# A change to a kernel

A Trainium2 kernel in raw Bass. Each change is traced through the code before it is run; then its result is given, and at the end why.

## The inputs

From the reference program:

~~~python
D_MODEL = 2048
BATCH = 1
SEQ = 256
DEPTH = 1
D_MIX = D_MODEL
HG_DK = 128
HG_DV = 128
HG_WIDTH = D_MIX // 2
HG_HEADS = HG_WIDTH // HG_DV
HG_QK = HG_HEADS * HG_DK
GDN_DK = 128
GDN_DV = 128
GDN_WIDTH = D_MIX - HG_WIDTH
GDN_HEADS = GDN_WIDTH // GDN_DV
GDN_QK = GDN_HEADS * GDN_DK
CONV_K = 4
CHUNK = 64
D_FF = 4 * D_MODEL
N_MOD = 6
EPS = 1e-6
HG_COLS = 2 * HG_QK + 2 * HG_WIDTH
GDN_CONV_CH = 2 * GDN_QK + GDN_WIDTH
GDN_COLS = GDN_CONV_CH + GDN_WIDTH + 2 * GDN_HEADS
IN_COLS = HG_COLS + GDN_COLS
HEAD_DIM = 64
Q_BLOCK = 128
RMS_EPS = 1e-6
MASK_VALUE = -1e30
ALIBI_MAX_EXP = 8.0
FOX_HEADS = 7
NSA_HEADS = 8
NSA_KV_GROUPS = 2
NSA_CMP_LEN = 32
NSA_CMP_STRIDE = 16
NSA_SEL_BLOCK = 64
NSA_TOP_N = 16
NSA_WINDOW = 512
NSA_FORCE_SCORE = 1e4
DIL_CONFIGS = ((128, 1), (512, 4), (2048, 16))
DIL_HEADS_PER_GROUP = 3
DIL_HEADS = DIL_HEADS_PER_GROUP * len(DIL_CONFIGS)
DIFF_HEADS = 4
DIFF_QK_DIM = 64
DIFF_V_DIM = 2 * DIFF_QK_DIM
NSA_KV = NSA_KV_GROUPS * HEAD_DIM
def setup_inputs(seed=0):
    out = dict(first_inputs(seed))
    for name, value in second_inputs(seed + 1).items():
        if name != "x":
            out[name + "_2"] = value
    return out
def setup_inputs(seed=0):
    import zlib
    import numpy as np
    out = dict(_drawn_inputs(seed))
    spreads = {}
    factors = {'post_mix_norm': 3.46,
     'pre_ffn_norm': 3.545,
     'post_ffn_norm': 3.823,
     'hg_norm': 4.441,
     'gdn_norm': 5.573,
     'ada_b_2': 2.953,
     'norm_mix_g_2': 8.0,
     'norm_ffn_g_2': 8.0,
     'fox_f_bias_2': 40.287,
     'nsa_cmp_pos_2': 7.829,
     'diff_lambda_2': 6.421,
     'diff_subln_g_2': 49.244,
     'final_norm_g_2': 21.22}
    for name, (base, spread) in spreads.items():
        noise = np.random.default_rng([zlib.crc32(name.encode()), seed]).standard_normal(out[name].shape)
        drawn = base * np.exp(spread * noise) if base else spread * noise
        out[name] = __import__('jax').numpy.asarray(drawn.astype(out[name].dtype))
    for name, factor in factors.items():
        out[name] = (out[name] * factor).astype(out[name].dtype)
    return out
~~~

## The kernel

This version passes the check below. Parts that the changes do not touch are left out, as marked.

~~~python
from contextlib import ExitStack
import numpy as np
import concourse.bass as bass
from concourse import mybir
ALU = mybir.AluOpType
ACT = mybir.ActivationFunctionType
AX = mybir.AxisListType
F32 = mybir.dt.float32
F32R = mybir.dt.float32r
I32 = mybir.dt.int32
P = 128
SEQ = 256
# ... lines 13 to 19 left out
KG = 4
# ... lines 21 to 31 left out
C_PREMIX, C_POSTMIX, C_PREFFN, C_POSTFFN = (VEC_AT["norms"] + 16 * n for n in range(4))
# ... lines 33 to 37 left out
class Chain:
    def __init__(self, sem):
        self.sem, self.n = sem, 0
    def mark(self, ins):
        self.n += 1
        ins.then_inc(self.sem, 1)
        return self.n
    def link(self, eng, ins):
        eng.wait_ge(self.sem, self.mark(ins))
# ... lines 47 to 53 left out
        self.source, self.unit, self.turns, self.first = source, unit, turns, first
# ... lines 55 to 63 left out
def refill(sp, core, stream, i, q):
# ... lines 65 to 70 left out
    else:
        sp.wait_ge(core.used, i * stream.unit + (stream.first + q - RING + 1))
# ... lines 73 to 111 left out
def add_bias(nc, core, which, chunk, chunks, bank=ADA_BANK):
    at, n = NT * chunk, NT * chunks
# ... lines 114 to 125 left out
class Ada:
    def __init__(self, ctx, nc, core, parts, turns, slots=ASLOTS, ring=None, acc=None, folded=True, rows=None):
        self.slots, self.landed, self.folded = slots, core.ada_landed[slots], folded
        self.nc, self.core, self.turns = nc, core, turns
# ... lines 130 to 150 left out
        _, which, chunk0, stride = self.parts[c]
        at, first = next((at, first) for of, first, _, at in self.groups if of == which)
        return i * stride + (at + chunk0 - first)
    def load(self, queue, i, q):
        w, _, chunk0, stride = self.parts[q // AGROUPS]
# ... lines 156 to 172 left out
        nc, core, n = self.nc, self.core, self.per_turn
# ... lines 174 to 207 left out
    def sum_part(self, pe, i, c, bank=ADA_BANK):
        nc, core = self.nc, self.core
        _, which, chunk0, stride = self.parts[c]
# ... lines 211 to 220 left out
        nc, core, chunks = self.nc, self.core, self.turns * self.per_turn
        pe.wait_ge(core.ada_sums_ready, self.chunks0 + chunks)
        for which, first, n, at in self.groups:
            ins = fold_rows(nc, core, ADA_BANK, ada_column(which, first), self.rows[:, at:at + n, :])
        ins.then_inc(core.ada_sums_taken, chunks)
    def add_biases(self, dve):
        dve.wait_ge(self.core.ada_sums_taken, self.chunks0 + self.turns * self.per_turn + 1)
# ... lines 228 to 231 left out
        for _, which, chunk0, stride in self.parts:
# ... lines 233 to 242 left out
        kt = KG * kg + k
# ... lines 244 to 250 left out
    at, sums = NT * chunk, NT * PE_CHUNKS.index(chunk)
# ... lines 252 to 267 left out
def phase_setup(nc, core, t, ada):
# ... lines 269 to 273 left out
    with ExitStack() as ctx:
        x_in, vec_in, c_in, small_in, ones_done, ident_done, vec_t, c_t, x_t, x_free, made = (
            ctx.enter_context(nc.semaphore(n)) for n in
# ... lines 277 to 279 left out
        block = ctx.enter_context(nc.Block())
        @block.sync
        def _(sp):
            rows = lambda a, r: a.rearrange("l n -> (l n)").rearrange("(r p) -> r p", p=P)
            sp.dma_start(c_rows[0:KT], rows(t["c"], KT)).then_inc(c_in, 16)
            sp.dma_start(c_rows[KT:2 * KT], rows(t["c_2"], KT)).then_inc(c_in, 16)
            sp.dma_start(x_rows, t["x"][0].rearrange("(t p) f -> p t f", p=P)).then_inc(x_in, 16)
            for n in range(4):
                ada.load(sp, 0, n)
            prefetch(sp, core, pe_stream)
            for n in range(4, FIRST_ASLOTS):
                ada.load(sp, 0, n)
            loads, groups = len(DVE_CHUNKS) * AGROUPS, pe_stream.groups
            rest = loads - FIRST_ASLOTS - LAST_LOADS
            for g in range(RING, groups):
                refill(sp, core, pe_stream, g // pe_stream.unit, g % pe_stream.unit)
                at = g - RING
                for n in range(rest * at // (groups - RING), rest * (at + 1) // (groups - RING)):
                    ada.load_when_free(sp, 0, FIRST_ASLOTS + n)
            prefetch(sp, core, core.streams["in_1"])
            for n in range(loads - LAST_LOADS, loads):
                ada.load_when_free(sp, 0, n)
        @block.gpsimd
        def _(pool):
            nc.gpsimd.memset(core.ident[:], 0.0).then_inc(core.pool.sem, 1)
            core.pool.n += 1
            pool.wait_ge(core.pool.sem, core.pool.n)
            nc.gpsimd.affine_select(out=core.ident[:], in_=core.ident[:], compare_op=ALU.not_equal, fill=1.0,
                                    base=0, pattern=[[-1, P]], channel_multiplier=1).then_inc(ident_done, 1)
            nc.gpsimd.memset(core.ones[:], 1.0).then_inc(ones_done, 1)
            pool.wait_ge(ones_done, 1)
            core.pool.link(pool, nc.gpsimd.memset(core.eps[:], EPS))
            core.pool.link(pool, nc.gpsimd.memset(core.one[:], 1.0))
            core.eps_made = core.pool.n
            core.pool.link(pool, nc.gpsimd.memset(core.fold[:], 0.0))
            for g in range(P // FOLD):
                core.pool.link(pool, nc.gpsimd.affine_select(
                    out=core.fold[:], in_=core.fold[:], compare_op=ALU.not_equal, fill=1.0, base=-FOLD * g,
                    pattern=[[-1, FOLD]], channel_multiplier=1))
            for n in range(len(LEVELS)):
                level_mask(nc, core, pool, core.up_mask, 0, n)
            core.pool.link(pool, nc.gpsimd.memset(core.pick[:], 0.0))
            core.pool.link(pool, nc.gpsimd.affine_select(
                out=core.pick[:], in_=core.pick[:], compare_op=ALU.not_equal, fill=1.0, base=0,
                pattern=[[-1, HH], [0, P]], channel_multiplier=1))
        @block.scalar
        def _(act):
# ... lines 327 to 363 left out
            act.wait_ge(core.pool.sem, core.eps_made)
# ... lines 365 to 368 left out
        @block.tensor
        def _(pe):
            pe.wait_ge(ident_done, 1)
            pe.wait_ge(c_in, 32)
            nc.tensor.transpose(core.ps[:, 5, 0:2 * KT], c_rows, core.ident[0:32, 0:32]).then_inc(c_t, 1)
            pe.wait_ge(x_in, 16)
            for j in range(KT // 2):
                if j >= 4:
                    pe.wait_ge(x_free, j - 3)
                for f in range(2):
                    for tt in range(TT):
                        ins = nc.tensor.transpose(core.ps[:, j % 4, (f * TT + tt) * P:(f * TT + tt + 1) * P],
                                                  x_rows[:, tt, (2 * j + f) * P:(2 * j + f + 1) * P], core.ident[:])
                ins.then_inc(x_t, 1)
            pe.wait_ge(vec_in, 16 * 16)
            for n, (name, rows) in enumerate(VEC_PARTS):
                ins = nc.tensor.transpose(core.ps[:, 4, VEC_AT[name]:VEC_AT[name] + rows],
                                          vec_rows[0:rows, n, :], core.ident[0:rows, 0:rows])
            ins.then_inc(vec_t, 1)
            pe.wait_ge(core.act.sem, 1)
            pe.wait_ge(ones_done, 1)
            for g in range(pe_stream.groups):
                ada_group(nc, core, pe, g)
                if g in SUM_BEHIND_GROUP:
                    c = SUM_BEHIND_GROUP.index(g)
                    ada.sum_part(pe, 0, c, SUM_BANKS[c])
                if g == 1:
                    for k in range(KT):
                        if k % 4 == 0:
                            pe.wait_ge(sq_ready, k // 4 + 1)
                        ins = nc.tensor.matmul(core.ps[:, SUMS_SETUP, 0:SEQ], core.ones[:], core.big[:, k, :],
                                               start=(k == 0), stop=(k == KT - 1))
                    ins.then_inc(sums_ready, 1)
        @block.vector
        def _(dve):
# ... lines 404 to 412 left out
            dve.wait_ge(core.act.sem, 1)
# ... lines 414 to 418 left out
            nc.vector.tensor_tensor(lb_tmp[:, 0, :], a, lb_tmp[:, 3, :], ALU.subtract).then_inc(made, 1)
            nc.vector.tensor_tensor(lb_tmp[:, 3, :], b, lb_tmp[:, 3, :], ALU.subtract).then_inc(made, 1)
            steps(KT, 2 * KT)
            dve.wait_ge(core.act.sem, 4)
# ... lines 423 to 444 left out
SUM_BEHIND_GROUP, SUM_BANKS = (2, 3, 5, 6, 7), (7, 7, 5, 5, 4)
SUMS_X = 4
SUMS_Y = 5
class Link:
    def __init__(self, sems, name, n, roots):
        self.name = name
        self.y_squared, self.y_summed, self.y_scaled, self.x_added, self.x_squared, self.x_summed, self.root, \
            self.x_scaled, self.squares_added = sems
        self.ys, self.sums, self.adds, self.roots, self.tiles = KT * n, n, 8 * n, roots, KT * n
WARM_BANK = 6
def keep_warm(nc, core, pe, products):
    for _ in range(products):
        nc.tensor.matmul(core.ps[:, WARM_BANK, 0:P], core.ident[:], core.ones[:], start=True, stop=True)
def sum_tiles(nc, core, pe, bank, squares, tiles):
    for k in tiles:
        ins = nc.tensor.matmul(core.ps[:, bank, 0:SEQ], core.ones[:], squares(k), start=(k == 0), stop=(k == KT - 1),
                               skip_group_check=True)
    return ins
class Additions:
    def __init__(self, nc, core, link, squares, ready, points, sum_point):
        self.nc, self.core, self.link, self.squares, self.ready = nc, core, link, squares, ready
# ... lines 466 to 484 left out
        self.nc, self.core, self.link = nc, core, link
# ... lines 486 to 517 left out
    def __init__(self, nc, core, link, at, square_points, sum_points, gained=None, points=None, sum_point=None):
        self.nc, self.core, self.link, self.at, self.gained = nc, core, link, at, gained
# ... lines 520 to 562 left out
class Entry:
    def __init__(self, nc, core, link, gain, which, shift, scale, x_squares, y_squares=None, y=None, y_gain=None,
                 y_gate=None):
        self.nc, self.core, self.link = nc, core, link
# ... lines 567 to 574 left out
    def sums(self, pe):
        link = self.link
        keep_warm(self.nc, self.core, pe, 8 if self.y is None else 14)
# ... lines 578 to 581 left out
        keep_warm(self.nc, self.core, pe, 14)
# ... lines 583 to 599 left out
        nc, core, v = self.nc, self.core, self.core.dve
# ... lines 601 to 612 left out
        nc, core, link, hT = self.nc, self.core, self.link, self.core.hT
# ... lines 614 to 642 left out
    def low(self, dve, k):
        dve.wait_ge(self.core.x_high, KT * self.x0 + k + 1)
        self.nc.vector.scalar_tensor_tensor(out=self.x[:, k, 1, :], in0=self.core.hT[:, k, :],
                                            scalar=self.shift_of(k), in1=self.x[:, k, 0, :].bitcast(F32),
                                            op0=ALU.add, op1=ALU.subtract).then_inc(self.core.x_low, 1)
def phase_split_product(nc, core, name, following, chunk_steps, ada=None, ada_turns=None, entry=None, leaving=None, late=None):
    st = core.streams[name]
# ... lines 650 to 652 left out
    per_chunk = st.unit // chunks
    tiles_per_turn = KG * st.unit
    wide = per_chunk > 4
    halves_of = lambda q: (q % 2, q // 2) if wide else (q // per_chunk, q % per_chunk)
    last_group = [st.unit - 2, st.unit - 1] if wide else [per_chunk - 1, 2 * per_chunk - 1]
    def place(q, k):
        c, group = halves_of(q)
# ... lines 660 to 665 stand in the diff
            "p (s k n) -> p s k n", s=ASLOTS, k=AK)
        ada = Ada(ctx, nc, core, ada, with_ada, ring=ring) if ada else None
        x = ctx.enter_context(nc.sbuf_tensor(f"h_parts_{g0}", [P, depth if wide else KT, 2, SEQ], F32R))
        w = ctx.enter_context(nc.sbuf_tensor(f"weight_parts_{g0}", [P, depth, 2, CW], F32R))
        if entry:
            entry.allocate(ctx, x, x0)
        block = ctx.enter_context(nc.Block())
        def loop(eng, first, end):
            if wide or st.turns == 2:
# ... lines 675 to 678 left out
        def x_slot(i, kt):
            return (i * (KG * st.unit // 2) + kt) % depth if wide else kt
        def row_tile(i, q, k):
            return i * tiles_per_turn + (KG * (g0 + q) + k)
        def acc(c, nt):
            return core.ps[:, 2 * c + nt // 2, (nt % 2) * SEQ:(nt % 2 + 1) * SEQ]
        def tile_done(eng, i, c, nt):
            if nt < 2:
                eng.wait_ge(core.tile_ready, i * chunks + (tr0 + c + 1))
            else:
                eng.wait_ge(core.parts_used, row_tile(i, last_group[c] + 1, 0))
# ... lines 690 to 697 left out
        @block.sync
        def _(sp):
            load_rest(sp, core, st)
            if following:
                prefetch(sp, core, core.streams[following])
        @block.scalar
        def _(act):
            def high_x(n):
                if not wide:
                    tiles = slice(4 * n, 4 * n + 4)
                    nc.scalar.activation(x[:, tiles, 0, :], core.hT[:, tiles, :], ACT.Copy).then_inc(core.x_high, 4)
            def high(i, q):
                fills = st.unit // RING
                act.wait_ge(core.landed[q % RING], i * (16 * fills) + 16 * ((st.first + q) // RING + 1))
                for k in range(0, KG, take):
                    c, kt = place(q, k)
                    held = (KG * q + k) % depth
                    if g0 or KG * q + k >= depth or not isinstance(i, int):
                        act.wait_ge(core.parts_used, row_tile(i, q, k) + (take - depth))
                    if wide and c == 0:
                        at = slice(x_slot(i, kt), x_slot(i, kt) + take)
                        nc.scalar.activation(x[:, at, 0, :], core.big[:, kt:kt + take, :], ACT.Copy)
                    nc.scalar.activation(w[:, held:held + take, 0, :], core.ring[:, q % RING, k:k + take, :], ACT.Copy
                                         ).then_inc(core.high_ready, take)
            def turn(i, first=1):
                for q in range(first, st.unit):
# ... lines 724 to 728 left out
            if entry:
                high(0, 0)
                entry.square_x(act)
                high(0, 1)
                entry.root_of_x(act)
                entry.high(act, 0)
                entry.high(act, 1)
                high(0, 2)
                entry.high(act, 2)
                high(0, 3)
                entry.high(act, 3)
# ... lines 740 to 761 left out
            for i in loop(act, 1 if entry or late else 0, st.turns - 1):
# ... lines 763 to 765 left out
            turn(st.turns - 1)
            if leaving:
                leaving.before_last_squares()
            if leaving and leaving.y_stays:
                for nt in range(NT):
                    tile_done(act, st.turns - 1, chunks - 1, nt)
                    leaving.square_last(nt, acc(chunks - 1, nt))
            else:
                empty_rest(act, "act", st.turns - 1)
            if leaving:
                leaving.root(act)
        @block.vector
        def _(dve):
            def low_x(n):
                if not wide:
                    tiles = slice(4 * n, 4 * n + 4)
                    dve.wait_ge(core.x_high, KT * x0 + 4 * (n + 1))
                    nc.vector.tensor_tensor(x[:, tiles, 1, :], core.hT[:, tiles, :], x[:, tiles, 0, :].bitcast(F32),
                                            ALU.subtract).then_inc(core.x_low, 4)
            def low(i, q, with_sums):
                for k in range(0, KG, take):
# ... lines 787 to 796 stand in the diff
                        ins.then_inc(core.used, 1)
                    else:
                        ins.then_inc(core.low_ready, 1 if take == 1 else KG - 1)
                    start = 4 if entry and isinstance(i, int) and i == 0 else 1
                    if with_sums and start <= q < st.unit - 1:
                        n, slots, at = (ada.per_turn * KT, KG * (st.unit - 1 - start) // take,
                                        (KG * (q - start) + k) // take)
                        for s in range(n * at // slots, n * (at + 1) // slots):
                            ada.step(dve, i, s)
            def turn(i, with_sums, first=1):
                for q in range(first, st.unit):
# ... lines 808 to 812 left out
            done, last = 0, st.turns - 1
            if entry:
                entry.factors(dve)
                entry.add_y(dve)
                low(0, 0, False)
                entry.invert(dve)
                for n in range(4):
                    entry.scale_and_low(dve, n)
# ... lines 821 to 847 left out
            turn(last, with_ada == st.turns)
# ... lines 849 to 853 left out
        @block.tensor
        def _(pe):
            def turn(i):
                for q in range(st.unit):
                    if leaving:
                        leaving.on_pe(pe, i, q)
                    for k in range(KG):
                        c, kt = place(q, k)
                        accs = [acc(c, nt) for nt in range(NT)]
                        first, last = kt == 0, kt == tiles_per_turn // 2 - 1
                        cols = [slice(nt * P, (nt + 1) * P) for nt in range(NT)]
                        held = (KG * q + k) % depth
                        xk = x[:, x_slot(i, kt)]
                        if entry:
                            if c == 0 and isinstance(i, int) and i == 0:
                                pe.wait_ge(core.x_low, KT * x0 + kt + 1)
                        elif not wide and c == 0 and k == 0:
                            pe.wait_ge(core.x_low, KT * x0 + 4 * (kt // 4 + 1))
                        pe.wait_ge(core.high_ready, row_tile(i, q, k) + 1)
                        for nt in range(NT):
                            if first and nt % 2 == 0:
# ... lines 875 to 880 stand in the diff
                            pe.wait_ge(core.used, i * st.unit + (st.first + q + 1))
                        for nt in range(NT):
                            nc.tensor.matmul(accs[nt], w[:, held, 0, cols[nt]], xk[:, 1, :], start=False, stop=False,
# ... lines 884 to 886 left out
                            if last and nt == 1:
                                ins.then_inc(core.tile_ready, 1)
                        ins.then_inc(core.parts_used, 1)
                    if late and i == 0 and q == 0:
                        late.sums(pe)
            done = 0
            if entry:
                entry.sums(pe)
                turn(0)
                done = 1
            for i in loop(pe, done, with_ada):
                turn(i)
            if ada:
                ada.sum_rows(pe)
            for i in loop(pe, max(with_ada, done), st.turns):
# ... lines 902 to 907 stand in the diff
                if ring is not None:
                    pool.wait_ge(core.x_low, KT * (x0 + 1))
                ada.first_loads(pool)
                ada.other_loads(pool)
    core.split_groups += st.groups
    core.split_phases += 0 if wide else 1
    core.tiles_ready_n += chunks * st.turns
    for c in range(chunks):
        core.claimed[c] += NT * st.turns
# ... lines 917 to 919 left out
        self.at, self.order = {}, []
# ... lines 921 to 930 left out
        before = self.at[name] - self.COUNT
# ... lines 932 to 938 left out
        self.banks, self.order, self.at = banks, [], {}
# ... lines 940 to 943 left out
        before = len(self.order) - len(self.banks)
# ... lines 945 to 948 left out
        self.at[name] = len(self.order)
# ... lines 950 to 978 left out
def phase_in_1(nc, core, w_ada, w_in):
    st = core.streams["in_1"]
    big, ps, hT = core.big, core.ps, core.hT
    TILES = KG * st.unit
    SLOTS = TILES * st.turns
    LAST = st.turns - 1
# ... lines 985 to 999 left out
    def place(k):
        return k // 2, k % 2, 2 * (k % 2) + k // 2
    with ExitStack() as ctx:
# ... lines 1003 to 1019 left out
        block = ctx.enter_context(nc.Block())
# ... lines 1021 to 1025 left out
        @block.sync
        def _(sp):
            for g in range(RING, st.groups):
                i, q = g // st.unit, g % st.unit
                refill(sp, core, st, i, q)
                for n in AFTER_REFILL.get(q, ()):
                    if 1 <= i + n // st.unit < st.turns:
                        ada.load_when_free(sp, i - 1 + n // st.unit, n % st.unit)
            prefetch(sp, core, core.streams["out_1"])
        @block.tensor
        def _(pe):
            def gates():
# ... lines 1038 to 1048 left out
                nc.tensor.matmul(ps[0:HH, bank, 0:SEQ], core.ident[0:2 * HH, HH:2 * HH], both_gates, start=True,
# ... lines 1050 to 1078 left out
            def values():
                for n in range(4):
# ... lines 1081 to 1084 left out
                    for j in range(4):
                        ins = nc.tensor.transpose(ps[:, bank, j * P:(j + 1) * P],
                                                  big[:, HI + 2 * n + j // 2, (j % 2) * P:(j % 2 + 1) * P],
                                                  core.ident[:])
# ... lines 1089 to 1106 left out
            def mean_squares():
                for n in range(4):
# ... lines 1109 to 1111 left out
                    nc.tensor.matmul(ps[:, bank, :], core.ones[:], X[:, 0, 512 * n:512 * n + 512], start=True,
                                     stop=True, skip_group_check=True).then_inc(for_heads.filled, 1)
            def key_squares():
                for n in range(8):
                    yield from pace.until(qk_fill_slots[n])
                    pe.wait_ge(s["qk_squared"], n // 4 + 1)
                    bank = for_heads.claim(pe, ("ssq", n), "act")
                    nc.tensor.matmul(ps[:, bank, :], core.ones[:], rooted(n // 4)[:, 512 * (n % 4):512 * (n % 4) + 512],
                                     start=True, stop=True, skip_group_check=True).then_inc(for_heads.filled, 1)
            pace = Pace([gates(), diagonal()] + [level(l) for l in range(NL)]
                        + [values(), key_squares(), outputs(), mean_squares()])
            for slot in range(SLOTS):
                i, q, k = slot // TILES, slot % TILES // KG, slot % KG
                c, row, part = place(k)
                kt = 2 * q + row
                if i == 0 and c == 0 and kt % 4 == 0:
                    pe.wait_ge(core.x_low, KT * x0 + kt + 4)
                pe.wait_ge(core.high_ready, slot + 1)
# ... lines 1130 to 1151 left out
        @block.gpsimd
        def _(pool):
            tapped = core.rs
            turn_ada.first_loads(pool)
            turn_ada.other_loads(pool)
            pool.wait_ge(core.x_low, KT * (x0 + 1))
            pool.wait_ge(for_heads.emptied["act"], for_heads.release_of("gates"))
            for part, first in ((0, 0), (1, 0), (2, HH)):
                if part == 1:
                    pool.wait_ge(s["conv_act"], 1)
                if part == 2:
                    pool.wait_ge(s["diff_ready"], NL)
                evicted(pool, GQ + part * HH)
                for j in range(HH):
                    src, to = big[:, GQ + part * HH + j, :], hT[:, first + j, :]
                    weight = lambda tap: core.cols[:, C_CONV + tap * 3 * HH + part * HH + j:
                                                   C_CONV + tap * 3 * HH + part * HH + j + 1]
                    nc.gpsimd.tensor_scalar(to, src, weight(3), None, ALU.mult)
                    for tap in (2, 1, 0):
                        back = 3 - tap
                        core.pool.link(pool, nc.gpsimd.tensor_scalar(tapped[:, back:SEQ], src[:, 0:SEQ - back],
                                                                     weight(tap), None, ALU.mult))
                        ins = nc.gpsimd.tensor_tensor(to[:, back:SEQ], to[:, back:SEQ], tapped[:, back:SEQ], ALU.add)
                        core.pool.link(pool, ins)
                pool.sem_inc(s["convolved"], 1)
        @block.scalar
        def _(act):
            def high_x(n):
                tiles = slice(4 * n, 4 * n + 4)
# ... lines 1181 to 1278 left out
            for slot in range(SLOTS):
# ... lines 1280 to 1285 left out
                nc.scalar.activation(w[:, k, 0, :], core.ring[:, g % RING, part, :], ACT.Copy
                                     ).then_inc(core.high_ready, 1)
# ... lines 1288 to 1296 left out
        def _(dve):
            v = core.dve
            def last_factors():
# ... lines 1300 to 1304 left out
                dve.wait_ge(v.sem, v.n)
# ... lines 1306 to 1309 left out
            def low_x(n):
                tiles = slice(4 * n, 4 * n + 4)
                dve.wait_ge(core.x_high, KT * x0 + 4 * (n + 1))
                nc.vector.tensor_tensor(x[:, tiles, 1, :], hT[:, tiles, :], x[:, tiles, 0, :].bitcast(F32),
                                        ALU.subtract).then_inc(core.x_low, 4)
# ... lines 1315 to 1347 left out
            def level(l):
# ... lines 1349 to 1363 left out
                else:
                    nc.vector.tensor_tensor(x1, b1, ref, ALU.subtract).then_inc(s["diff_ready"], 1)
# ... lines 1366 to 1382 left out
            def gated():
# ... lines 1384 to 1406 left out
                for m in range(2):
                    yield from pace.until(mean_slot + 25 + m)
                    half = slice(m * 1024, (m + 1) * 1024)
                    if m == 0:
                        dve.wait_ge(s["silu_ready"], 1)
                        dve.wait_ge(v.sem, scaled)
# ... lines 1413 to 1431 left out
            for slot in range(SLOTS):
                i, k = slot // TILES, slot % KG
                g, part = slot // KG, place(k)[2]
                dve.wait_ge(core.high_ready, slot + 1)
# ... lines 1436 to 1459 left out
def phase_gdn(nc, core, w_ada):
    big, ps = core.big, core.ps
# ... lines 1462 to 1482 left out
    with ExitStack() as ctx:
# ... lines 1484 to 1486 left out
        sem = lambda n: ctx.enter_context(nc.semaphore(n))
        silu_ready, eg_ready, \
            g1_ready, g1_exp, nt_ready, tu_ready, r0_ready, eg_bc, qd_ready, sq_ready, \
            rs_ready, r1_ready, qkm_ready = (sem(n) for n in (
# ... lines 1491 to 1506 left out
        block = ctx.enter_context(nc.Block())
# ... lines 1508 to 1512 left out
        def _(pool):
            nc.gpsimd.affine_select(out=incl[:], in_=core.ones[:], compare_op=ALU.is_ge, fill=0.0,
                                    base=0, pattern=[[1, P]], channel_multiplier=-1)
            core.pool.link(pool, nc.gpsimd.affine_select(out=strict[:], in_=core.ones[:], compare_op=ALU.is_gt,
                                                         fill=0.0, base=0, pattern=[[1, P]], channel_multiplier=-1))
            made["strict"] = core.pool.n
            ada.first_loads(pool)
            for n in reversed(range(len(LEVELS))):
                level_mask(nc, core, pool, low_mask, 1, n)
                made[n] = core.pool.n
                if n in (4, 2):
                    for load in range(4 + (4 - n), 6 + (4 - n)):
                        ada.load_when_free(pool, 0, load)
            for load in range(8, len(GDN_CHUNKS) * AGROUPS):
                ada.load_when_free(pool, 0, load)
        @block.scalar
        def _(act):
# ... lines 1530 to 1555 left out
                    ins = nc.scalar.activation(KTOK[:, 4 * n + j, :], quad_ps(("kt", n))[:, j, :], ACT.Copy,
                                               scale=pc[:, 5, 4 * n + j:4 * n + j + 1])
# ... lines 1558 to 1583 left out
            act.wait_ge(a.sem, a.n)
# ... lines 1585 to 1679 left out
        def _(dve):
# ... lines 1681 to 1700 left out
            def strict_products(half, masked):
# ... lines 1702 to 1704 left out
                dve.wait_ge(v.sem, masked)
# ... lines 1706 to 1720 left out
            dve.wait_ge(core.pool.sem, made["strict"])
# ... lines 1722 to 1729 left out
            dve.wait_ge(v.sem, identities)
            dve.wait_ge(core.pool.sem, made[len(LEVELS) - 1])
# ... lines 1732 to 1737 left out
            for l, L in enumerate(inv_levels):
                m = LEVELS.index(L)
                dve.wait_ge(core.pool.sem, made[m])
# ... lines 1741 to 1792 left out
            for n, at in enumerate(quarters):
                dve.wait_ge(v.sem, gated + n)
                dve.wait_ge(rs_ready, n + 1)
                v.mark(nc.vector.tensor_tensor(o[:, at], o[:, at], GB[:, at], ALU.mult))
            dve.wait_ge(v.sem, v.n)
# ... lines 1798 to 1827 left out
def phase_write_out(nc, core, link, x_squares, out):
# ... lines 1829 to 1832 left out
    with ExitStack() as ctx:
# ... lines 1834 to 1836 left out
        block = ctx.enter_context(nc.Block())
# ... lines 1838 to 1844 left out
        def _(pe):
            for n in range(NB - 2):
                turn(pe, n)
            pe.wait_ge(link.x_squared, link.adds + 8)
            x_squares.sum(pe, range(12, 16)).then_inc(link.x_summed, 1)
            for n in range(NB - 2, NB):
                pe.wait_ge(gained, 1)
                if n == NB - 1:
                    pe.wait_ge(link.root, link.roots + 1)
                turn(pe, n)
# ... lines 1855 to 1858 left out
        def _(act):
            x_squares.square(6)
            act.wait_ge(link.x_summed, link.sums + 1)
            nc.scalar.activation(rs[:], core.ps[:, SUMS_COLUMNS, 0:TT], ACT.Sqrt, bias=core.eps[:], scale=1.0 / D
                                 ).then_inc(link.root, 1)
            act.wait_ge(link.x_scaled, link.tiles + 1)
            for n in range(0, NB, 2):
                act.wait_ge(turned, n + 1)
                dst, src, scale = block_of(n)
                nc.scalar.activation(dst, src, ACT.Copy, scale=scale).then_inc(copied_act, 1)
        @block.vector
        def _(dve):
            for k in range(12, 16):
                ins = nc.vector.tensor_scalar(core.hT[:, k, :], core.xT[:, k, :],
                                              core.cols[:, C_FINAL + k:C_FINAL + k + 1], None, ALU.mult)
            ins.then_inc(gained, 1)
            dve.wait_ge(link.root, link.roots + 1)
            nc.vector.reciprocal(rs[:], rs[:]).then_inc(link.x_scaled, 1)
            dve.wait_ge(link.x_scaled, link.tiles + 1)
            for n in range(1, NB, 2):
                dve.wait_ge(turned, n + 1)
                dst, src, scale = block_of(n)
                nc.vector.tensor_scalar(dst, src, scale, None, ALU.mult).then_inc(copied_dve, 1)
        @block.sync
        def _(sp):
            rows = out[0].rearrange("(t p) f -> p t f", p=P)
            for n in range(4):
                t, f = n % 2, 1024 * (n // 2)
                if t == 0:
                    sp.wait_ge(copied_act, 2 * (n // 2) + 2)
                else:
                    sp.wait_ge(copied_dve, 2 * (n // 2) + 2)
                sp.dma_start(rows[:, t, f:f + 1024], y[:, t, f:f + 1024]).then_inc(stored, 16)
            sp.wait_ge(stored, 64)
# ... lines 1893 to 1941 left out
        at, width, _ = IN_2[2 * i + q // 4]
# ... lines 1943 to 1982 left out
def phase_mixer(nc, core, entry, mix, t, w_ada_2):
    st = core.streams["in_2"]
    g0, x0 = core.split_groups, core.split_phases
    big, ps, tok = core.big, core.ps, tokens(core)
# ... lines 1987 to 1997 left out
    def row_tile(c, kt):
        return KG * (g0 + 4 * c) + kt
    with ExitStack() as ctx:
# ... lines 2001 to 2028 left out
        block = ctx.enter_context(nc.Block())
        @block.sync
        def _(sp):
            for g in range(RING, st.groups):
                refill(sp, core, st, g // TURN, g % TURN)
            prefetch(sp, core, core.streams["out_2"])
        @block.tensor
        def _(pe):
# ... lines 2037 to 2044 left out
            def compress():
# ... lines 2046 to 2073 left out
                for g in range(GROUPS):
                    rows = slice(g * HD, (g + 1) * HD)
# ... lines 2076 to 2081 left out
                for n in range(4):
# ... lines 2083 to 2086 left out
                    for j in range(4):
                        ins = nc.tensor.transpose(ps[0:N_CMP, bank, j * P:(j + 1) * P], sc[:, 4 * n + j, :],
                                                  core.ident[:])
# ... lines 2090 to 2095 left out
            def fox_gates():
# ... lines 2097 to 2099 left out
                for c in range(TT):
                    ins = nc.tensor.transpose(ps[0:FOX, bank, c * P:(c + 1) * P], tok[:, c, V_FOXF:V_FOXF + FOX],
                                              core.ident[:])
# ... lines 2103 to 2106 left out
                for c in range(TT):
                    ins = nc.tensor.transpose(ps[:, bank, c * FOX:(c + 1) * FOX], frow[:, 2, c * P:(c + 1) * P],
                                              core.ident[0:FOX, 0:FOX])
                ins.then_inc(for_heads.filled, 1)
            def pack(n):
                start = PACK_SLOTS[n]
                kind, maps, _, _ = packs[n]
                for m in range(0, len(maps), 2):
# ... lines 2115 to 2119 left out
                    for c, (a, b) in enumerate(halves):
                        for out, (qt, kt, half, (table, _)) in zip(outs, two):
                            rows = slice(half * HD, (half + 1) * HD)
# ... lines 2123 to 2132 left out
                for i in range(0, blocks, 4):
# ... lines 2134 to 2137 left out
                    for j in range(i, min(i + 4, blocks)):
                        ins = nc.tensor.transpose(ps[:, bank, (j - i) * P:(j - i + 1) * P],
                                                  S[:, n % 2, j // 3, (j % 3) * P:(j % 3 + 1) * P], core.ident[:])
# ... lines 2141 to 2168 left out
            entry.sums(pe)
            for c, banks in enumerate(chunks):
                chunk_width = IN_2[c][1]
                for kt in range(KT):
# ... lines 2173 to 2192 left out
                                                       start=(kt == 0 and i == 0 and j == 0),
                                                       stop=(kt == KT - 1 and i == 2 and j == len(units) - 1),
                                                       skip_group_check=True)
                    ins.then_inc(core.parts_used, 1)
                    pace.at(KT * c + kt)
            for slot in range(SLOTS, LAST_SLOT):
                pace.at(slot)
        @block.scalar
        def _(act):
            a = core.act
            for n in range(2):
                for g in range(GROUPS):
                    act.dma_start(mix.W2[0:HD, n, g * HD:(g + 1) * HD], t["nsa_cmp_w2_2"][0, n]
                                  ).then_inc(mix.w_in, 16)
# ... lines 2207 to 2209 left out
            def load_compress_weights():
                yield from pace.until(18)
                act.wait_ge(core.x_low, KT * (x0 + 1))
                for g in range(GROUPS):
                    rows = slice(g * HD, (g + 1) * HD)
# ... lines 2215 to 2218 left out
            def empty(c):
                chunk_width = IN_2[c][1]
                act.wait_ge(core.parts_used, row_tile(c + 1, 0))
# ... lines 2222 to 2243 left out
            def compress():
# ... lines 2245 to 2254 left out
                for g in range(GROUPS):
                    rows = slice(g * HD, (g + 1) * HD)
# ... lines 2257 to 2278 left out
            def pack(n):
# ... lines 2280 to 2301 left out
                for u, pair in enumerate(pairs[n]):
                    yield from pace.until(start + 34 + 5 * u)
                    bank = for_heads.wait_filled(act, ("heads", n, u))
                    for y, (row, width, _) in enumerate(pair):
                        rows = slice(row % P, row % P + width)
# ... lines 2307 to 2310 left out
            def high(c, kg):
                g, width = st.first + 4 * c + kg, IN_2[c][1]
                act.wait_ge(core.landed[g % RING], 16 * (g // RING + 1))
                for k in range(KG):
                    kt = KG * kg + k
                    act.wait_ge(core.parts_used, row_tile(c, kt) - (KG - 1))
                    nc.scalar.activation(w[:, k, 0, 0:width], core.ring[:, g % RING, k, 0:width], ACT.Copy
                                         ).then_inc(core.high_ready, 1)
# ... lines 2319 to 2322 left out
            entry.square_x(act)
# ... lines 2324 to 2335 left out
        def _(pool):
            nc.gpsimd.iota(disti[:, 0:P], [[-1, P]], base=0, channel_multiplier=1)
            nc.gpsimd.iota(disti[:, P:PAIRED], [[-1, SEQ]], base=P, channel_multiplier=1)
            nc.gpsimd.iota(cmpi, [[P, TT], [-16, N_CMP]], base=-31, channel_multiplier=1).then_inc(s["iota_done"], 1)
            core.pool.link(pool, nc.gpsimd.memset(far, FAR))
            nc.gpsimd.memset(blk, 0.0)
            nc.gpsimd.memset(mix.VC[:], 0.0).then_inc(s["masks_ready"], 1)
            pool.wait_ge(s["dist_f"], 1)
            for n in range(4):
                for c, (lo, hi) in enumerate(halves):
                    nc.gpsimd.affine_select(out=mix.dist[:, n, lo:hi], in_=mix.dist[:, n, lo:hi], compare_op=ALU.is_ge,
                                            fill=FAR, base=P * c, pattern=[[-1, hi - lo]], channel_multiplier=1)
            nc.gpsimd.affine_select(out=mix.valid_cmp[:], in_=mix.dist_cmp[:], compare_op=ALU.is_ge, fill=FAR,
                                    base=-31, pattern=[[P, TT], [-16, N_CMP]], channel_multiplier=1
                                    ).then_inc(s["causal_done"], 1)
            pool.wait_ge(s["causal_done"], 1)
            nc.gpsimd.affine_select(out=mix.dist[:, 1, P:PAIRED], in_=mix.dist[:, 1, P:PAIRED], compare_op=ALU.is_ge,
                                    fill=FAR, base=0, pattern=[[1, SEQ]], channel_multiplier=-1
                                    ).then_inc(s["causal_done"], 1)
            for_scores.wait_filled(pool, "hidden")
            v = w_ada_2.rearrange("(k p) n -> p k n", p=P)
            for step in range(KT * MOD_CHUNKS):
                n, k = step // KT, step % KT
                if step >= MOD_RING:
                    pool.wait_ge(s["mod_steps"], step - MOD_RING + 1)
                pool.dma_start(mod_ring[:, step % MOD_RING, :], v[:, k, (MOD_CHUNK + n) * CW:(MOD_CHUNK + n + 1) * CW]
                               ).then_inc(mod_landed[step % MOD_RING], 16)
        @block.vector
        def _(dve):
# ... lines 2365 to 2546 left out
            def low(c, kg):
                width = IN_2[c][1]
                for k in range(KG):
                    kt = KG * kg + k
                    dve.wait_ge(core.high_ready, row_tile(c, kt) + 1)
                    ins = nc.vector.tensor_tensor(w[:, k, 1, 0:width],
                                                  core.ring[:, (st.first + 4 * c + kg) % RING, k, 0:width],
                                                  w[:, k, 0, 0:width].bitcast(F32), ALU.subtract)
                    ins.then_inc(core.low_ready if k < KG - 1 else core.used, 1)
                    pace.at(KT * c + kt)
            entry.factors(dve)
            entry.add_y(dve)
            low(0, 0)
            entry.invert(dve)
            for kg in range(4):
                entry.scale_and_low(dve, kg)
# ... lines 2563 to 2573 left out
class LateHeads:
    BANK = 5
    def __init__(self, nc, core, squared, summed, root, scaled, squares_at, roots_at):
        self.nc, self.core = nc, core
# ... lines 2578 to 2583 left out
    def sums(self, pe):
        pe.wait_ge(self.squared, 1)
        for n in range(2):
            self.nc.tensor.matmul(self.core.ps[:, self.BANK + n, :], self.core.ones[:],
                                  self.squares[:, 512 * n:512 * n + 512], start=True, stop=True,
                                  skip_group_check=True).then_inc(self.summed, 1)
    def root(self, act):
# ... lines 2591 to 2595 left out
        act.wait_ge(a.sem, a.n)
# ... lines 2597 to 2614 left out
def build(nc, t, out):
    with ExitStack() as ctx:
        core = Core()
        sb = lambda name, shape, dt=F32: ctx.enter_context(nc.sbuf_tensor(name, shape, dt))
        sem = lambda name: ctx.enter_context(nc.semaphore(name))
        core.ps = ctx.enter_context(nc.psum_tensor("accumulators", [P, 8, 512], F32))
        core.xT = sb("x_t", [P, KT, SEQ])
        core.hT = sb("h_t", [P, KT, SEQ])
        core.big = sb("wide", [P, 64, SEQ])
        core.ring = sb("weights", [P, RING, KG, CW])
        core.rows_ring = core.ring[:].rearrange("p s k n -> p s (k n)").rearrange("p s (k n) -> p s k n", n=2 * CW)
        core.cols = sb("small_vectors", [P, N_VEC])
        core.mod = sb("modulation", [P, 2, NMOD])
        core.c_act = sb("c_act", [P, 2 * KT])
        core.aff = sb("affine", [P, 1, KT])
        core.rs = sb("inv_rms", [P, SEQ])
        core.ident, core.ones = (sb(n, [P, P]) for n in ("ident", "ones"))
        core.pick = sb("pick", [HH, HH, P])
        core.eps, core.one = sb("eps", [P, 1]), sb("one", [P, 1])
        core.fold = sb("fold", [P, FOLD])
        core.used = sem("weights_used")
        core.landed = [sem(f"weights_landed_{s}") for s in range(RING)]
        core.free = [sem("low_accumulators_free"), sem("high_accumulators_free")]
        core.tile_ready, core.relu_steps = sem("tile_ready"), sem("relu_steps")
        core.act, core.dve, core.pool = (Chain(sem(f"{n}_steps")) for n in ("scalar", "vector", "pool"))
        core.x_high, core.x_low, core.high_ready, core.low_ready, core.parts_used = (
            sem(n) for n in ("x_high_ready", "x_low_ready", "high_ready", "low_ready", "parts_used"))
        core.split_groups, core.split_phases = 0, 0
# ... lines 2643 to 2648 stand in the diff
        core.ada_landed_n = {IN_1_ASLOTS: 0, ASLOTS: 0, FIRST_ASLOTS: 0}
        core.ada_steps, core.ada_sums_ready, core.ada_sums_taken = (
            sem(f"ada_{n}") for n in ("steps", "sums_ready", "sums_taken"))
        core.streams, at = {}, 0
# ... lines 2653 to 2657 left out
        for name, source, unit, turns in (
# ... lines 2659 to 2669 left out
            core.streams[name] = Stream(source, unit, turns, at)
            at += unit * turns
# ... lines 2672 to 2693 left out
        core.lb = for_mixing("lower_bounds", [P, 2, HH])
        core.up_mask = for_mixing("up_mask", [P, len(LEVELS), P])
        core.gates = for_mixing("gates", [HH, 2 * SEQ])
        core.gdn_cols = for_mixing("gdn_cols", [HH, 4])
        core.w_gates = for_mixing("w_gates", [P, KT, 2 * HH])
# ... lines 2699 to 2705 left out
        links = [sem(n) for n in ("y_squared", "y_summed", "y_scaled", "x_added", "x_squared", "x_summed", "root",
# ... lines 2707 to 2714 left out
        entry = Entry(nc, core, after_out_1, C_PREFFN, 0, 3 * KT, 4 * KT, XSquares(nc, core, after_out_1, 0, {}, {}),
                      y_squares, y, C_POSTMIX, 2 * KT)
        phase_split_product(nc, core, "ff_1", "ff_2", on("act", square_relu), ada=[(w_ada_2, 1, 0, 1)], entry=entry)
# ... lines 2718 to 2721 left out
        entry = Entry(nc, core, after_ff_2, C_MIX2, 1, 0, KT, XSquares(nc, core, after_ff_2, 0, {}, {}), y_squares,
                      core.hT, C_POSTFFN, 5 * KT)
        with ExitStack() as mix_ctx:
            mix = mixer_memory(nc, core, mix_ctx)
            phase_mixer(nc, core, entry, mix, t, w_ada_2)
        evicted = lambda half, turns: NT + core.claimed[half] + NT * turns
# ... lines 2728 to 2732 left out
        late = LateHeads(nc, core, *(sem(f"late_heads_{n}") for n in ("squared", "summed", "root", "scaled")),
# ... lines 2734 to 2761 left out
~~~

## The check

Each version is built for the chip and then run in the instruction-level simulator with its race detector on. The run must end, and the outputs must be finite and agree with the reference within bounds. A version can fail by a data race, a semaphore race, a deadlock, NaN or inf, wrong values, a read of memory that it has not written, or a refusal by the build. The simulator fills memory that was never written with NaN and refuses most reads of bytes that still belong to an earlier tile.

## Change 1, to the kernel above

~~~diff
--- before.py
+++ after.py
@@ -660,6 +660,7 @@
         return c, KG * group + k
     depth = 2 * KG
     take = depth // KG
+    wide0 = core.wide_lows
     with ExitStack() as ctx:
         with_ada = (ada_turns or st.turns) if ada else 0
         ring = None if wide else core.hT[:].rearrange("p a b -> p (a b)").rearrange(
@@ -787,10 +788,6 @@
                     c, kt = place(q, k)
                     held = (KG * q + k) % depth
                     dve.wait_ge(core.high_ready, row_tile(i, q, k) + take)
-                    if wide and c == 0:
-                        at = slice(x_slot(i, kt), x_slot(i, kt) + take)
-                        nc.vector.tensor_tensor(x[:, at, 1, :], core.big[:, kt:kt + take, :],
-                                                x[:, at, 0, :].bitcast(F32), ALU.subtract)
                     ins = nc.vector.tensor_tensor(w[:, held:held + take, 1, :], core.ring[:, q % RING, k:k + take, :],
                                                   w[:, held:held + take, 0, :].bitcast(F32), ALU.subtract)
                     if k + take == KG:
@@ -875,6 +872,8 @@
                                 pe.wait_ge(core.free[c], i * NT + (f0[c] + nt + 2))
                             nc.tensor.matmul(accs[nt], w[:, held, 0, cols[nt]], xk[:, 0, :],
                                              start=(first and nt % 2 == 0), stop=False, skip_group_check=True)
+                        if wide and c == 0:
+                            pe.wait_ge(core.wide_low, wide0 + i * (tiles_per_turn // 2) + kt + 1)
                         if k < KG - take:
                             pe.wait_ge(core.low_ready, i * ((KG - 1) * st.unit) + ((KG - 1) * (g0 + q) + k + 1))
                         else:
@@ -902,6 +901,19 @@
                 turn(i)
             if leaving:
                 leaving.last_sums(pe)
+        if wide:
+            @block.gpsimd
+            def _(pool):
+                for i in range(st.turns):
+                    for q in range(0, st.unit, 2):
+                        for k in range(0, KG, take):
+                            kt = place(q, k)[1]
+                            at = slice(x_slot(i, kt), x_slot(i, kt) + take)
+                            pool.wait_ge(core.high_ready, row_tile(i, q, k) + take)
+                            nc.gpsimd.tensor_tensor(x[:, at, 1, :], core.big[:, kt:kt + take, :],
+                                                    x[:, at, 0, :].bitcast(F32), ALU.subtract
+                                                    ).then_inc(core.wide_low, take)
+            core.wide_lows += st.turns * tiles_per_turn // 2
         if ada:
             @block.gpsimd
             def _(pool):
@@ -2643,6 +2655,7 @@
         core.tiles_ready_n, core.claimed = 0, [0, 0]
         core.ada_chunks, core.ada_folded = 0, 0
         core.ada_folds = sem("ada_folds")
+        core.wide_low, core.wide_lows = sem("wide_low_ready"), 0
         core.norm_sems = [sem(n) for n in ("squares_ready", "sums_ready", "root_ready")]
         core.scaled = sem("input_scaled")
         core.ada_landed = {n: [sem(f"ada_landed_{n}_{s}") for s in range(n)] for n in (IN_1_ASLOTS, ASLOTS, FIRST_ASLOTS)}
~~~

### Trace

1. Hunks in order.
 - `wide0 = core.wide_lows` takes a build-time base.
 - The DVE `low` loses its `if wide and c == 0` subtraction into `x[:, at, 1, :]`.
 - The PE gains `pe.wait_ge(core.wide_low, wide0 + i * (tiles_per_turn // 2) + kt + 1)` for wide, c == 0, after the high matmuls.
 - A `@block.gpsimd` body under `if wide:` does the same subtraction, increments `core.wide_low` by `take`, and adds to `core.wide_lows`.
 - `build` creates the semaphore `wide_low_ready` and the counter 0.

2. Shapes. `depth = 8`, `take = 2`. Wide means `per_chunk > 4`. A stream with 64 K-tiles per chunk, the size of `core.big` at `[P, 64, SEQ]`, has `per_chunk = 16` and `unit = 32`. Then `tiles_per_turn = 128`, with 64 tiles of x a turn. `place(q, k)` gives c = q % 2 and kt = 4*(q//2)+k. The Pool's `range(0, st.unit, 2)` visits q = 0, 2, ..., 30, exactly the c = 0 groups, and kt = 0, 2, ..., 62.

3. Do the new counts meet? Turn 0, q = 0, k = 0: Pool increments 0 to 2; PE waits 1, then 2 for kt = 1. Middle, q = 16, k = 2: kt = 34; Pool reaches 36, PE waits 35 and 36. Last of turn 0: kt = 63, wait 64, Pool reaches 64. Turn 1, kt = 0: wait 65, Pool's first increment gives 66. The base after the phase is `st.turns * tiles_per_turn // 2`, that is 64 per turn, so a later wide phase starts on the right value. `wide0` is a local taken before the update. Only the Pool increments this semaphore, so no foreign increment can meet a wait.

4. Does the Pool read `x[..., 0, :]` after ACT writes it? ACT issues the x copy, then the w copy with `then_inc(core.high_ready, take)`. The Pool waits `row_tile(i, q, k) + take`: for q = 0, k = 0 with `g0` base B this is 4B+2, the increment of that w copy. The Trainium skill's page on PSUM calls the ScalarE queue strict FIFO, and the x copy stands before the w copy; the removed DVE code relied on the same increment. The read is ordered.

5. May the Pool overwrite `x[:, at, 1, :]` while the PE reads the previous occupant? Slot of kt = 8 (q = 4, k = 0) was held by kt = 0, read at q = 0 and finally at q = 1, flat tile 4. ACT waited `parts_used >= row_tile(i, 4, 0) + 2 - 8`, flat 10, before its x copy, so tiles 0 to 9 are done. The second tile of the pair, kt = 1, was last read at flat tile 5, also covered. The Pool comes behind ACT through `high_ready`, and the order carries over.

6. Turn boundary: x_slot(1, 0) = 64 % 8 = 0, previously kt = 56 of turn 0, read finally at q = 29, flat 116. The wait at turn 1, q = 0 is 128 - 6 = 122. Closed.

7. Can ACT rewrite `x[..., 0, :]` while the Pool still reads it? ACT's flat-10 wait needs PE tile 0, which passed `wide_low >= 1`, met only on completion of the Pool instruction covering tiles 0 and 1. The reuse wait contains the Pool's read.

8. Does the PE wait for low x at c = 1? The new wait is skipped there. At q = 1 the PE uses kt 0 to 3, waited for at q = 0 on this same in-order queue. Low x for q = 1 is therefore already present.

9. The removed DVE block took no wait with it: `dve.wait_ge(core.high_ready, ...)` stays for the w subtraction, and the increments of `used` and `low_ready` stay on that instruction. The low half of x no longer hangs on those counts; the new PE wait stands before every `xk[:, 1, :]` matmul.

10. Legality. All operands are SBUF, so the Pool's lack of PSUM access does not matter. `tensor_tensor` subtract is elementwise on GpSimd; other code already calls `nc.gpsimd.tensor_tensor`. The output is F32R, as on DVE. The bitcast input is F32. Each Q7 core serves its own 16 partitions, and consecutive Pool subtractions touch different slots of `x`, so they need no wait between them. Sharing an SBUF port with DVE costs time only.

11. `core.big` is now read by the Pool. Can a later writer overtake? Any writer ordered behind the last tile's `parts_used` or `tile_ready` is behind PE matmuls that waited for the Pool. An early writer of a tile of `big` that ACT has yet to read in turn 1 would already break that read. The leaving lines are left out and not judged.

12. Is there a cycle? Pool waits ACT, ACT waits PE six tiles back, PE waits Pool on the current tile. For q = 2 the ACT wait is flat 2 to 4, so the Pool's work on q = 0 precedes it. No cycle by itself.

13. What if a wide phase also carries `ada`? Then `if ada:` makes a second gpsimd body behind the first, and `ada.first_loads(pool)` would follow all 64-tile turns. DVE's `ada.step` would want rows that the Pool issues only later, while the Pool needs `high_ready`, then PE, then `used` from DVE: a hang. `ring = None if wide` and `if ring is not None` allow for that pair. The only printed call with `ada` is `ff_1`, whose K is 16 tiles, 4 groups a chunk, not wide. The calls for the wide streams are left out, so this stays open.

14. Does the Pool's Python `range(st.turns)` match the others? `loop` singles out `wide or st.turns == 2`, whose body is left out; the counts work for unrolled integers.

15. Weighing: the riskiest new access is the Pool's write to the low half of x, closed by `high_ready` behind ACT's `parts_used` wait, and by `wide_low` before the PE reads. The remaining doubt is a hang if an unprinted wide call passes `ada`. The printed lines lead to a forecast that it passes.

Verdict before the run: it passes the check (chance of passing: 69 in 100).

### Result

The version deadlocked.

~~~text
DeadlockException: Deadlock detected!
simulate(): machine quiescent with 43 timeline(s) still parked — deadlock:
  core 0 I-11996: parked on SemWait { wait: SyncWait { sync_type: semaphore, id: 100, ant_name: Some("weights_used"), wait_mode: sem_ge_imm, wait_value: Some(154), wait_reg: None }, receive_overhead_ns: 0 }
  core 0 I-12145: parked on SemWait { wait: SyncWait { sync_type: semaphore, id: 102, ant_name: Some("weights_landed_1"), wait_mode: sem_ge_imm, wait_value: Some(1248), wait_reg: None }, receive_overhead_ns: 4 }
  core 0 I-12566: parked on SemWait { wait: SyncWait { sync_type: semaphore, id: 123, ant_name: Some("ada_landed_4_0"), wait_mode: sem_ge_imm, wait_value: Some(464), wait_reg: None }, receive_overhead_ns: 7 }
  core 0 I-13282: parked on SemWait { wait: SyncWait { sync_type: semaphore, id: 100, ant_name: Some("weights_used"), wait_mode: sem_ge_imm, wait_value: Some(154), wait_reg: None }, receive_overhead_ns: 29 }
[cut]
~~~

## Trying a fix

Step 13 found it, although the wide call's `ada` is unprinted: the cut message's `ada_landed_4_0` wait for 464 likely wants a load queued behind Pool's subtractions; `weights_used` at 154 and `weights_landed_1` at 1248 follow. Both Pool jobs need interleaving; either one first blocks the other.

~~~diff
--- before.py
+++ after.py
@@ -905,6 +905,16 @@
             @block.gpsimd
             def _(pool):
+                issued, per = 0, 0
+                if ada:
+                    ada.first_loads(pool)
+                    issued, per = ada.slots, ada.per_turn * AGROUPS
                 for i in range(st.turns):
                     for q in range(0, st.unit, 2):
+                        if ada:
+                            freed = i * per + per * max(q - 1, 0) // (st.unit - 2)
+                            target = min(with_ada * per, freed + ada.slots)
+                            for n in range(issued, target):
+                                ada.load_when_free(pool, n // per, n % per)
+                            issued = max(issued, target)
                         for k in range(0, KG, take):
                             kt = place(q, k)[1]
@@ -915,5 +925,5 @@
                                                     ).then_inc(core.wide_low, take)
             core.wide_lows += st.turns * tiles_per_turn // 2
-        if ada:
+        elif ada:
             @block.gpsimd
             def _(pool):
~~~

Before group q, Pool waits only for slots that DVE's steps through group q - 1 release, and issues what DVE wants through q + 1, so neither job holds the other for a small `per_turn`. The counts follow `low` with start 1. The risk is in left-out lines: `first_loads` is taken to issue `ada.slots` loads, as in `phase_gdn`, and `load_when_free` to number loads by turn and index. Memory is unchanged. A pass is more likely than not. Chance of passing: 77 in 100.

The patched version passed the check.

The run confirms that issuing the loads between the subtractions on the Pool ends the deadlock, in the simulator only; the patched version was not run on a chip. It cures the fault and keeps the change's low-x work on the Pool. The try guessed that `first_loads` issues `ada.slots` loads, how `load_when_free` numbers them, and that the wide call carries `ada`. The pass shows that a wide call carries `ada`, because without `ada` the patch leaves the failing program as it was. It fits the other two guesses but does not show the left-out lines. The pacing assumes start 1 in `low` and a small `per_turn`. It gives up some freedom to load ahead, because later loads now stand among the subtractions.

## Why change 1 failed

The deciding rule is that each engine runs one instruction stream in order, so the Pool issues its second body only after its first. Before the change the DVE subtracted low x, and the ada loads headed the Pool's queue. A chip would hang as well: the Trainium skill's page on debugging hangs lists unsatisfiable semaphore waits as a cause.

The trace in hindsight. Step 13 described nearly this cycle, then set it aside: "The only printed call with `ada` is `ff_1`, whose K is 16 tiles ... so this stays open." Step 15 then forecast a pass.

The printed code leaned the other way. `ring = None if wide else core.hT...` is used in the printed lines only through `Ada(..., ring=ring)` and `if ring is not None`, and that test stands inside `if ada:`. It can be false only in a wide phase that carries `ada`, so the code was written for the pair. Step 13 quoted both fragments and said that they allow for that pair, but did not take them as a sign that a wide call does carry `ada`.

Its chain also left out a leg. The message shows a wait for landed weights, which `high` on ACT makes. Those weights come from a refill, and `refill` waits for `core.used`, which the DVE increments, so ACT also depends on the DVE by a path that does not pass through PE.

Step 12's "No cycle by itself" holds for ACT, Pool and PE alone, but it omitted the DVE and the Pool's later body. The counts in steps 2 to 6 stand. The patched version keeps the Pool's subtractions and places the loads among them.

To carry over. When a loop that waits on a phase's progress is placed ahead of DMA issues on the same engine's queue, check whether that progress needs those DMAs. A guard such as `if ring is not None` inside `if ada:` shows which combinations the code expects, even where the call is not visible.
